# A change to a kernel

A Trainium2 kernel in raw Bass. Each change is traced through the code before it is run; then its result is given, and at the end why.

## The inputs

From the reference program:

~~~python
D_MODEL = 1024
BATCH = 1
SEQ = 1024
DEPTH = 1
DEC_BATCH = 8
DEC_SEQ = 8
PAST_LEN = 1024
PAGE_SIZE = 128
HEAD_DIM = 64
NSA_HEADS = 8
NSA_KV_HEADS = 2
NSA_GROUP = NSA_HEADS // NSA_KV_HEADS
CMP_BLOCK = 32
CMP_STRIDE = 16
CMP_HIDDEN = 2 * HEAD_DIM
SEL_BLOCK = 64
N_SELECT = 16
WINDOW = 512
FOX_HEADS = 8
N_BUCKETS = 32
MAX_DISTANCE = 128
D_FF = 2816
CONV_W = 3
PLE_DIM = 256
Q_BLOCK = 128
ALPHA = (2.0 * DEPTH) ** 0.25
BETA = (8.0 * DEPTH) ** -0.25
LN_EPS = 1e-5
NSA_Q_W = NSA_HEADS * HEAD_DIM
NSA_KV_W = NSA_KV_HEADS * HEAD_DIM
NSA_GATE_W = NSA_HEADS * 3
FOX_W = FOX_HEADS * HEAD_DIM
IN_SPLITS = (NSA_Q_W, 6 * NSA_KV_W, NSA_GATE_W, FOX_W, FOX_W, FOX_W, FOX_HEADS, D_MODEL, D_MODEL)
D_IN = sum(IN_SPLITS)
kernel_name = "hybrid_nsa_fox_decoder_step"
~~~

The reference program's inputs, by name, type and shape:

~~~text
x_prompt: float32 [1, 1024, 1024]
x_sample: float32 [8, 8, 1024]
p_prompt: float32 [1, 1, 1024, 256]
p_sample: float32 [1, 8, 8, 256]
cache_fox_kv: float32 [1, 80, 128, 2, 8, 64]
cache_fox_logf: float32 [1, 80, 128, 8]
cache_nsa_kv: float32 [1, 80, 128, 4, 2, 64]
state_nsa_win: float32 [1, 8, 512, 2, 2, 64]
state_ffn_conv: float32 [1, 8, 2, 2816]
page_table: int32 [8, 8]
w_in: float32 [1, 1024, 4896]
b_forget: float32 [1, 8]
nsa_cmp_pe: float32 [1, 2, 32, 64]
nsa_cmp_w1: float32 [1, 2, 32, 64, 128]
nsa_cmp_w2: float32 [1, 2, 128, 64]
rel_bias: float32 [32, 8]
w_branch_a: float32 [1, 512, 1024]
w_branch_b: float32 [1, 512, 1024]
w_out: float32 [1, 1024, 1024]
ln1_g: float32 [1, 1024]
ln1_b: float32 [1, 1024]
ln2_g: float32 [1, 1024]
ln2_b: float32 [1, 1024]
w_ffn_up: float32 [1, 1024, 2816]
w_ffn_gate: float32 [1, 1024, 2816]
ffn_conv_w: float32 [1, 3, 2816]
ffn_conv_b: float32 [1, 2816]
w_ffn_down: float32 [1, 2816, 1024]
w_ple: float32 [1, 256, 1024]
w_ple_gate: float32 [1, 1024, 1024]
~~~

## The kernel

This version passes the check below. Parts that the changes do not touch are left out, as marked.

~~~python
from contextlib import ExitStack
import concourse.bass as bass
from concourse import mybir
F32 = mybir.dt.float32
I32 = mybir.dt.int32
ALU = mybir.AluOpType
ACT = mybir.ActivationFunctionType
P = 128
D = 1024
KD = D // P
T = 1024
NREQ, TQ = 8, 8
PAST = 1024
PAGE = 128
NPAGE = PAST // PAGE
# ... lines 16 to 19 left out
HD = 64
NG, NKVH = 4, 2
FW = 512
CMP_N = (T - 32) // 16 + 1
WINDOW = 512
# ... lines 25 to 28 left out
ALPHA = 2.0 ** 0.25
# ... lines 30 to 45 left out
class Core:
    def __init__(self, nc, dram, ctx):
        self.nc, self.dram, self.ctx, self.live = nc, dram, ctx, []
        self.ps = ctx.enter_context(nc.psum_tensor("ps", [P, 8, 512], F32))
        self.bank = self.ps[:].rearrange("p b n -> p (b n)")
# ... lines 51 to 58 left out
    def scratch(self, name, shape):
        return self.nc.dram_tensor(name, shape, F32, kind="Internal").ap()
PIECES = ((0, 512), (512, 800), (800, 1312), (1312, W_N))
def project_rows(k, keep, io):
    nc, ps, bank = k.nc, k.ps, k.bank
    with ExitStack() as local:
        def sb(name, shape):
            return local.enter_context(nc.sbuf_tensor(name, shape, F32))
# ... lines 67 to 83 left out
        def _(sp):
# ... lines 85 to 95 left out
            for i, (t0, m) in enumerate(tiles):
                rows = slice(t0, t0 + m)
# ... lines 98 to 171 left out
        def _(act):
# ... lines 173 to 178 left out
            for i, (t0, m) in enumerate(tiles):
# ... lines 180 to 186 left out
                nc.scalar.copy(win_gate[0:m, i % 2, :], ps[0:m, 3, 0:288]).then_inc(win_staged, 1)
# ... lines 188 to 227 left out
def bias_tile(io, h, masked, first, rows, width):
    row = io["bias_rows"][h if isinstance(h, int) else bass.ds(h, 1)]
    return bass.AP(row.tensor, row.offset + (NDIST if masked else 0) + DIST0 + first, [[2 * NDIST - 1, rows], [1, width]])
def load_compressor(eng, io, cw, there):
    for kv in range(2):
        eng.dma_start(cw.w1[:, kv], io["nsa_cmp_w1"][0, kv].rearrange("(l two) d k -> (two d) l k", two=2)).then_inc(there, 16)
        eng.dma_start(cw.w2[:, kv], io["nsa_cmp_w2"][0, kv]).then_inc(there, 16)
        eng.dma_start(cw.pe[:, kv], io["nsa_cmp_pe"][0, kv].rearrange("(l two) d -> (two d) l", two=2), allow_slow_non_contiguous=True).then_inc(there, 16)
COMPRESSOR_DMAS = 6
class Compressor:
    def __init__(self, sb, tag):
# ... lines 239 to 245 stand in the diff
        for l in range(16):
            mm = pe.matmul(out[:, kv:kv + 1], cw.w1[:, kv, l, :], cw.pe[:, kv, l:l + 1], start=(l == 0), stop=(l == 15))
    return mm
def hidden_layer(pe, cw, out):
# ... lines 250 to 256 stand in the diff
    for h in range(2):
        pe.matmul(out[h * HD:(h + 1) * HD, 0:CMP_N], cw.w2[:, 0, :], cw.hid[:, 0, h, :], start=True, stop=True)
    for h in range(2):
        mm = pe.matmul(out[0:CMP_N, HD + h * HD:HD + (h + 1) * HD], cw.hid[:, 1, h, :], cw.w2[:, 1, :], start=True, stop=True)
    return mm
def prepare_prompt(k, keep, io):
    nc, ps, bank = k.nc, k.ps, k.bank
    with ExitStack() as local:
        def sb(name, shape):
            return local.enter_context(nc.sbuf_tensor(name, shape, F32))
# ... lines 267 to 270 left out
        logf_pages, past = sb("logf_pages", [P, NPAGE, NREQ * 8]), sb("past_sums", [NREQ * 8, PAST + NREQ * TQ])
# ... lines 272 to 276 left out
        cw = Compressor(sb, "_p")
        raw = sb("cmp_raw_p", [P, 4, 4, 2, HD])
        wn_in, wf_in, nsa_ready, fox_ready, nsa_saved, fox_saved = k.sems(
            "wn_in", "wf_in", "nsa_ready", "fox_ready", "nsa_saved", "fox_saved")
        (bias_in, z_done, act_done, dve_step, logf_done, logf_stored, logf_turned, logfT_done, table_set,
         table_ready, rev_done, rev_stored, toeplitz_done, sums_done, sums_stored, x_kept) = k.sems(
            "bias_in", "z_done", "act_done", "dve_step", "logf_done", "logf_stored", "logf_turned", "logfT_done",
            "table_set", "table_ready", "rev_done", "rev_stored", "toeplitz_done", "sums_done", "sums_stored", "x_kept")
        (cw_in, raw_in, pb_ready, pb_saved, raw_turned, rawT_a, rawT_b, hid_ready, hid_saved, kcvc_ready,
         kcvc_saved) = k.sems(
            "cw_in", "raw_in", "pb_ready", "pb_saved", "raw_turned", "rawT_a", "rawT_b", "hid_ready", "hid_saved",
            "kcvc_ready", "kcvc_saved")
        (ids_in, pages_in, pages_turned, past_a, past_b, new_in, past_set, past_stored, gates_stored, kept_new) = k.sems(
            "ids_in", "logf_pages_in", "logf_pages_turned", "past_a", "past_b", "new_logf_in", "past_set", "past_stored",
            "gates_stored", "kept_new")
        io["toeplitz_done"] = toeplitz_done
        cache_pages = io["cache_fox_logf"].shape[1]
        w_in = io["w_in"][0].rearrange("(k p) f -> p k f", p=P)
        pieces = split(2 * NDIST, 464)
        block = local.enter_context(nc.Block())
        @block.sync
        def _(sp):
            def nsa_weights(g):
                for kvh in range(NKVH):
                    c = C_NQ + kvh * NG * HD + g * HD
# ... lines 302 to 309 stand in the diff
            bf_row = io["b_forget"]
            nsa_weights(0)
            sp.dma_start(bf[:], bass.AP(bf_row.tensor, 0, [[0, P], [1, 8]])).then_inc(bias_in, 16)
            sp.dma_start(table[0:32, :], io["rel_bias"]).then_inc(bias_in, 16)
            sp.dma_start(onehot[:], io["c_onehot"]).then_inc(bias_in, 16)
            fox_weights(0)
            sp.dma_start(keep.page_ids[:], bass.AP(io["page_table"].tensor, 0, [[NREQ * NPAGE, 1], [1, NREQ * NPAGE]])).then_inc(ids_in, 16)
            load_compressor(sp, io, cw, cw_in)
            src = io["o_nsa_kv"][0:T, 0:256].rearrange("(r q two) (c d) -> r two q c d", q=P, two=2, d=HD)
            for r in range(4):
                for par in range(2):
                    sp.dma_start(raw[:, r, :, par, :], src[r, par]).then_inc(raw_in, 16)
            for g in range(1, NG):
                sp.wait_ge(nsa_ready, g)
                nsa_weights(g)
# ... lines 325 to 354 stand in the diff
            pool.wait_ge(table_set, 1)
            nc.gpsimd.memset(one[:], 1.0).then_inc(table_set, 1)
            pool.wait_ge(table_set, 2)
# ... lines 358 to 363 left out
        def _(pe):
# ... lines 365 to 372 left out
            def nsa(g):
                queries(g, 0, w_nsa, wn_in, 32, nsa_ready, nsa_saved)
# ... lines 375 to 385 left out
            pe.wait_ge(bias_in, 48)
# ... lines 387 to 401 left out
            pe.wait_ge(cw_in, 16 * COMPRESSOR_DMAS)
            pe.wait_ge(logfT_done, 2)
            position_bias(pe, cw, ps[:, 6, :]).then_inc(pb_ready, 1)
            pe.wait_ge(raw_in, 16 * 8)
# ... lines 406 to 410 left out
            pe.wait_ge(rawT_a, 1)
            turn_raw(2)
            nsa(2)
            pe.wait_ge(rawT_b, 1)
            turn_raw(3)
            fox(2)
# ... lines 417 to 425 stand in the diff
            compressed_kv(pe, cw, ps[:, 6, :]).then_inc(kcvc_ready, 1)
            fox(3)
        @block.scalar
        def _(act):
# ... lines 430 to 438 left out
            for n, (s, w_) in enumerate(pieces):
                act.wait_ge(table_ready, n + 1)
                nc.scalar.copy(rev[:, s:s + w_], ps[0:8, 6 + n % 2, 0:w_]).then_inc(rev_done, 1)
# ... lines 442 to 445 left out
            for h in range(8):
                act.dma_start(io["bias_rows"][h], bass.AP(io["rev"].tensor, h * 2 * NDIST, [[0, P], [1, 2 * NDIST]])).then_inc(toeplitz_done, 16)
            for s in range(0, NT, 4):
                m = min(4, NT - s)
                act.wait_ge(logf_turned, s // 4 + 1)
                nc.scalar.copy(logfT[:, s * P:(s + m) * P], ps[0:8, 7 - s // 4 % 2, 0:m * P]).then_inc(logfT_done, 1)
# ... lines 452 to 458 stand in the diff
            for kv in range(2):
                nc.scalar.activation(cw.hid[:, kv].rearrange("p h n -> p (h n)"),
                                     ps[:, 7, kv * 2 * CMP_N:(kv + 1) * 2 * CMP_N], ACT.Gelu_apprx_tanh,
                                     bias=keep.cmp_bias[:, kv:kv + 1]).then_inc(hid_saved, 1)
            act.wait_ge(pages_turned, 1)
            nc.scalar.copy(past[:, 0:512], ps[0:NREQ * 8, 6, :]).then_inc(past_a, 1)
            save(3)
        @block.vector
        def _(dve):
            n = [0]
            def step(ins):
                n[0] += 1
                ins.then_inc(dve_step, 1)
# ... lines 472 to 476 left out
            dve.wait_ge(bias_in, 48)
# ... lines 478 to 496 left out
            dve.wait_ge(pb_ready, 1)
            nc.vector.tensor_copy(keep.cmp_bias[:], ps[:, 6, 0:2]).then_inc(pb_saved, 1)
# ... lines 499 to 505 stand in the diff
            dve.wait_ge(past_a, 1)
            dve.wait_ge(past_b, 1)
            dve.wait_ge(new_in, 16 * NREQ)
            nc.vector.tensor_tensor_scan(past[:, 0:PAST + TQ], one[:].broadcast_to([NREQ * 8, PAST + TQ]), past[:, 0:PAST + TQ], 0.0,
                                         ALU.mult, ALU.subtract).then_inc(past_set, 1)
            dve.wait_ge(past_set, 1)
            nc.vector.tensor_copy(past[:, PAST + TQ:].rearrange("p (b t) -> p b t", t=TQ),
                                  past[:, PAST:PAST + TQ].rearrange("p (o t) -> p o t", o=1).broadcast_to([NREQ * 8, NREQ - 1, TQ])).then_inc(past_set, 1)
            dve.wait_ge(kcvc_ready, 1)
            nc.vector.tensor_copy(keep.kcT[:, 0:CMP_N], ps[:, 6, 0:CMP_N]).then_inc(kcvc_saved, 1)
            nc.vector.tensor_copy(keep.vc[0:CMP_N, :], ps[0:CMP_N, 6, HD:HD + P]).then_inc(kcvc_saved, 1)
# ... lines 517 to 548 left out
def prompt_attention(k, keep, io):
    nc, ps, bank = k.nc, k.ps, k.bank
    with ExitStack() as local:
        def sb(name, shape):
            return local.enter_context(nc.sbuf_tensor(name, shape, F32))
        bias_slc = sb("bias_slc_sb", [P, 2, 2, T])
        bias_win = sb("bias_win_sb", [P, 2, 2, WINDOW + P])
# ... lines 556 to 571 left out
        win_copied, = k.sems("win_copied")
# ... lines 573 to 581 left out
        def _(sp):
            sp.dma_start(causal[:], io["c_causal"]).then_inc(mask_in, 16)
            sp.wait_ge(io["toeplitz_done"], 16 * 8)
            for turn in range(2):
                if turn:
                    sp.wait_ge(logits_done, 2 * pair_no(0, NTP - 1, CMP, 1) + 2)
                for j in range(2):
                    for half in range(2):
                        sp.dma_start(bias_slc[:, half, j, :],
                                     bias_tile(io, half * NG + 2 * turn + j, False, P - T, P, T)).then_inc(slc_in[j], 16)
                if turn:
                    sp.wait_ge(logits_done, 2 * pair_no(0, NTP - 1, WIN, 1) + 2)
                for half in range(2):
                    for j in range(2):
                        sp.dma_start(bias_win[:, half, j, :],
                                     bias_tile(io, half * NG + 2 * turn + j, True, -WINDOW, P, WINDOW + P)).then_inc(win_in, 16)
                if turn:
                    sp.wait_ge(logits_done, 2 * pair_no(0, NTP - 1, FOX, 1) + 2)
                for half in range(2):
                    for j in range(2):
                        row = io["neg_sums"][4 * turn + 2 * j + half:4 * turn + 2 * j + half + 1, :]
                        sp.dma_start(bias_fox[:, half, j, :], bass.AP(row.tensor, row.offset, [[0, P], [1, T]])).then_inc(fox_in, 16)
                if turn == 0:
                    sp.dma_start(io["o_win_sample"][:, 0:WINDOW - TQ, :],
# ... lines 606 to 612 stand in the diff
                wait_for = p.n if p.wide or (p.n and PAIRS[p.n - 1].wide) else p.n - 1
                if wait_for > 0:
                    pe.wait_ge(logits_done, 2 * wait_for)
                pieces = split(p.width)
                for s, w in pieces:
                    cols = slice(p.k0 + s, p.k0 + s + w)
                    for half in range(2):
                        rows = slice(half * HD, (half + 1) * HD)
# ... lines 621 to 678 left out
        def _(dve):
            def logits(p):
# ... lines 681 to 687 left out
                for half in range(2):
# ... lines 689 to 691 left out
                    if p.branch == FOX:
                        first = p.width - P
                        part = nmax[:, p.n % 4, half, 1:2]
# ... lines 695 to 804 left out
        def at(a, *shape):
            n = 1
            for s in shape:
                n *= s
            flat = arena[:, a:a + n]
            if len(shape) == 1:
                return flat
            names = " ".join("abcd"[:len(shape)])
            return flat.rearrange(f"p ({names}) -> p {names}", **{"abcd"[j]: s for j, s in enumerate(shape[:-1])})
# ... lines 814 to 829 left out
        self.sig, self.part = at(31232, 2, 2, 363), at(32684, 2, 363)
# ... lines 831 to 852 left out
NPAIR_R = NREQ // 2
# ... lines 854 to 889 left out
class Ring:
    BANKS = (0, 1, 2)
    def __init__(self):
        self.order = list(ring_entries())
        self.index = {(n, name): e for e, (n, name, _) in enumerate(self.order)}
        self.engine = [e for _, _, e in self.order]
        self.done = [sum(1 for x in self.engine[:i + 1] if x == self.engine[i]) for i in range(len(self.order))]
    def bank(self, n, name):
        return self.BANKS[self.index[n, name] % 3]
class RequestLayout:
    def __init__(self, keep, arena):
        xT = keep.xT[:].rearrange("p c n -> p (c n)")
        def cut(flat):
            spot = [0]
            def at(*shape, to=None):
                n = 1
                for s in shape:
                    n *= s
                if to is not None:
                    spot[0] = to
                part = flat[:, spot[0]:spot[0] + n]
                spot[0] += n
                if len(shape) == 1:
                    return part
                names = " ".join("abcd"[:len(shape)])
                return part.rearrange(f"p ({names}) -> p {names}", **{"abcd"[j]: s for j, s in enumerate(shape[:-1])})
            return at
        at = cut(arena)
        self.w1, self.w2 = at(2, 16, P), at(2, HD)
        self.raw = at(2, 4, 2, 384)
# ... lines 920 to 926 stand in the diff
        self.bias_win, self.win_new = at(WINDOW + TQ), at(P)
        self.fox_new = at(P)
        self.p_slc, self.p_win, self.p_cmp = at(PAST + 64), at(WINDOW + 64), at(64)
        self.pT_win, self.pT_cmp = at(5, P), at(P)
        self.importance, self.pick, self.block_mask, self.block_no, self.overlap = at(17), at(16), at(16), at(16), at(17)
# ... lines 932 to 938 stand in the diff
        at = cut(xT)
        self.values = at(4, 2, FW)
        self.p_fox = at(PAST + 64)
        self.pT_fox = at(9, P)
        self.neg_c = at(PAST + 64)
        self.o_fox = at(FW)
        self.q_fox = at(2, 2, 320)
def merge_weights(sp, at, io, there, e, cols_a, cols_b, cols):
# ... lines 947 to 951 left out
    for h in range(NKVH):
        sp.dma_start(at.w_branch[e][h * HD:(h + 1) * HD, 0], w_a[h][:, :, cols]).then_inc(there[e], 16)
    sp.dma_start(at.w_branch[e][:, 1], w_b[:, :, cols]).then_inc(there[e], 16)
def request_attention(k, keep, io, arena, x_back, m_there):
    nc, ps, bank = k.nc, k.ps, k.bank
    F0, F1, S0, S1, W = 3, 4, 5, 6, 7
    CMP_AT, SLC_NEW, WIN_NEW, IMP_AT, SAME_AT = 0, 64, 128, 0, 32
    N_ = NPAIR_R
    ring = Ring()
    at, ahead = RequestLayout(keep, arena), Layout(keep, arena)
    cache_pages = io["cache_fox_kv"].shape[1]
    k_in, v_in = k.sems(*(f"k_pages{s}_in" for s in range(4))), k.sems(*(f"v_pages{s}_in" for s in range(4)))
    (cw_in, raw_in, slc_v_in, win_in, neg_c_in, const_in, bias_in, filled_in) = k.sems(
        "cw_in_r", "raw_in_r", "slc_v_in", "win_in", "neg_c_in", "const_in_r", "bias_in_r", "filled_in")
    (ring_filled, ring_act, ring_dve, fox_scored, fox_logits, fox_exp, fox_inverse, fox_pv, o_saved,
     slc_ready, slc_logits, slc_exp, cmp_logits, cmp_exp, cmp_inverse,
     win_exp, imp_ready, imp_saved, pick_step, picked, slc_biased, nsa_coef, nsa_pv, nsa_step, nsa_saved, queries_ready,
     neg_c_ready, set_ready) = k.sems(
        "ring_filled", "ring_act", "ring_dve", "fox_scored", "fox_logits", "fox_exp",
        "fox_inverse", "fox_pv", "o_saved", "slc_ready", "slc_logits", "slc_exp",
# ... lines 972 to 985 stand in the diff
                        ids[n, r, p] = sp.value_load(keep.page_ids[0:1, (2 * n + r) * NPAGE + p:(2 * n + r) * NPAGE + p + 1],
                                                     min_val=0, max_val=cache_pages - 1)
            def fox_page(n, r, p, kv):
                return io["cache_fox_kv"][0, bass.ds(ids[n, r, p], 1)].rearrange("o t k h d -> (o t) k (h d)")[:, kv, :]
            def nsa_page(n, r, p):
                return io["cache_nsa_kv"][0, bass.ds(ids[n, r, p], 1)].rearrange("o t k h d -> (o t) (k h d)")
            def keys(n, p):
                if n or p >= 4:
                    sp.wait_ge(ring_filled, ring.index[(n, f"k{p - 4}b") if p >= 4 else (n - 1, f"k{p + 4}b")] + 1)
                for r in range(2):
                    sp.dma_start(at.pages[:, p % 4, r, :], fox_page(n, r, p, 0)).then_inc(k_in[p % 4], 16)
            def values(n, p):
                if n or p >= 4:
# ... lines 999 to 1011 stand in the diff
                sp.dma_start(at.neg_c, io["neg_rows"][n * P:(n + 1) * P, :]).then_inc(neg_c_in, 16)
            def window_and_values(n):
                if n:
                    sp.wait_ge(nsa_pv, n)
                for r in range(2):
                    sp.dma_start(at.win[:, r], io["state_nsa_win"][0, 2 * n + r].rearrange("(j p) k h d -> p j (k h d)", p=P)).then_inc(win_in, 16)
# ... lines 1018 to 1035 stand in the diff
                        keys(n + 1, p)
                window_and_values(n)
                if n + 1 < N_:
                    raw_rows(n + 1)
                    decay(n + 1)
                for p in range(4, NPAGE):
                    values(n, p)
            sp.wait_ge(ring_filled, ring.index[N_ - 1, "hidden1"] + 1)
# ... lines 1044 to 1046 left out
            sp.wait_ge(ring_filled, ring.index[N_ - 1, "out_fox"] + 1)
            sp.dma_start(keep.xT[:].rearrange("p c n -> p (c n)"), io["x_turned"]).then_inc(x_back, 16)
        @block.gpsimd
        def _(pool):
            def queries(n):
                for r in range(2):
                    tok = slice(T + (2 * n + r) * TQ, T + (2 * n + r + 1) * TQ)
                    for h in range(2):
                        rows = slice(h * HD, (h + 1) * HD)
                        nc.gpsimd.tensor_copy(at.q_fox[rows, n % 2, r, :].rearrange("p (c x) -> p c x", c=4)[:, :, h * 8:h * 8 + 8],
                                              keep.qfT[rows, :, tok]).then_inc(queries_ready, 1)
                        nc.gpsimd.tensor_copy(at.q_nsa[rows, n % 2, r, h * 32:(h + 1) * 32].rearrange("p (g t) -> p g t", t=TQ),
                                              keep.qT[rows, :, tok]).then_inc(queries_ready, 1)
# ... lines 1060 to 1068 left out
            pool.dma_start(at.overlap[0:CMP_N, :], io["c_overlap"]).then_inc(const_in, 16)
            for r in range(2):
                half = slice(r * 64, (r + 1) * 64)
# ... lines 1072 to 1083 stand in the diff
                    pool.wait_ge(neg_c_in, 16 * n + 16)
                    nc.gpsimd.tensor_tensor(at.neg_c[:, PAST:PAST + 64], at.neg_c[:, PAST:PAST + 64],
# ... lines 1086 to 1091 stand in the diff
                        for dst, src, w in ((at.slc_new, at.bias_slc, PAST), (at.win_new, at.bias_win, WINDOW)):
                            nc.gpsimd.tensor_copy(dst[half, 56 + 8 * r:64 + 8 * r], src[half, w:w + TQ]).then_inc(set_ready, 1)
                    pool.wait_ge(set_ready, 10)
                else:
                    pool.wait_ge(picked, n)
                    nc.gpsimd.tensor_tensor(at.p_slc[:, 0:PAST].rearrange("p (j n) -> p j n", n=SEL),
# ... lines 1098 to 1104 left out
        def _(pe):
# ... lines 1106 to 1119 left out
            def keys(n, p):
                pe.wait_ge(k_in[p % 4], 32 * (2 * n + p // 4 + 1))
                for r in range(2):
# ... lines 1123 to 1125 left out
                    mm.then_inc(ring_filled, 1)
# ... lines 1127 to 1139 left out
            def fox_new_scores(n):
# ... lines 1141 to 1146 left out
                mm.then_inc(ring_filled, 1)
            def raw_turns(n, kv):
                if kv == 0:
                    pe.wait_ge(raw_in, 256 * (n + 1))
                for par in range(2):
                    for r in range(2):
# ... lines 1153 to 1155 left out
                        mm.then_inc(ring_filled, 1)
            def slc_turns(n):
                for x in range(2):
                    for r in range(2):
# ... lines 1160 to 1162 left out
                        mm.then_inc(ring_filled, 1)
            def win_turns(n):
                pe.wait_ge(win_in, 32 * (n + 1))
                for r in range(2):
# ... lines 1167 to 1169 left out
                    mm.then_inc(ring_filled, 1)
            def prob_turns(n, name, probs, tiles):
# ... lines 1172 to 1174 left out
                mm.then_inc(ring_filled, 1)
            def new_prob_turns(n, name, probs, w):
                b = enter(n, name)
                turn(b, 0, w, probs).then_inc(ring_filled, 1)
# ... lines 1179 to 1189 left out
            def hidden(n, kv):
                if kv == 0:
                    pe.wait_ge(cw_in, 64)
                for par in range(2):
                    for r in range(2):
                        consumed(n, f"raw{kv}{par}{'ab'[r]}")
                b = enter(n, f"hidden{kv}")
# ... lines 1197 to 1203 stand in the diff
                consumed(n, "hidden1")
                b = enter(n, "compressed")
                for r in range(2):
                    for h in range(2):
                        pe.matmul(ps[h * HD:(h + 1) * HD, b, r * 64:r * 64 + CMP_N], at.w2[:, 0, :],
                                  at.hid[:, 0, (2 * r + h) * CMP_N:(2 * r + h + 1) * CMP_N], start=True, stop=True)
# ... lines 1210 to 1213 left out
                mm.then_inc(ring_filled, 1)
# ... lines 1215 to 1226 left out
            def small_scores(n):
# ... lines 1228 to 1234 left out
                mm.then_inc(ring_filled, 1)
            def win_scores(n):
# ... lines 1237 to 1241 left out
                mm.then_inc(ring_filled, 1)
            def out_fox(n):
# ... lines 1244 to 1247 left out
                mm.then_inc(ring_filled, 1)
# ... lines 1249 to 1270 left out
            for n in range(N_ + 1):
# ... lines 1272 to 1305 left out
                if late:
                    pe.wait_ge(nsa_saved, n)
                    b = enter(m, "out_nsa")
                    turn(b, 0, P, at.o_nsa).then_inc(ring_filled, 1)
# ... lines 1310 to 1329 left out
        def _(act):
            def save(n, name, dst, src):
                e = ring.index[n, name]
                assert ring.engine[e] == 0
                act.wait_ge(ring_filled, e + 1)
                nc.scalar.copy(dst, src).then_inc(ring_act, 1)
# ... lines 1336 to 1338 left out
            def tiles(b, m):
                return ps[:, b, 0:m * P].rearrange("p (t q) -> p t q", t=m)
            def raw_rows(n, kv, par):
# ... lines 1342 to 1349 stand in the diff
                act.wait_ge(ring_filled, e + 1)
                nc.scalar.activation(at.hid[:, kv, :], ps[:, ring.bank(n, f"hidden{kv}"), 0:4 * CMP_N], ACT.Gelu_apprx_tanh,
                                     bias=keep.cmp_bias[:, kv:kv + 1]).then_inc(ring_act, 1)
            for n in range(N_ + 1):
                now, late, m = n < N_, n > 0, n - 1
                for p in range(NPAGE):
                    if now:
                        if p >= 2:
                            act.wait_ge(fox_scored, NPAGE * n + p - 1)
# ... lines 1359 to 1361 left out
                    if late and p == 1:
                        act.wait_ge(ring_dve, ring.done[ring.index[m, "win_scores"]])
# ... lines 1364 to 1372 left out
                if now:
                    raw_rows(n, 0, 0)
                    act.wait_ge(fox_logits, 2 * n + 2)
                    exps(at.p_fox, PAST + 64, FOX_C, fox_exp)
                    raw_rows(n, 0, 1)
                    act.wait_ge(fox_scored, NPAGE * (n + 1))
# ... lines 1379 to 1391 left out
        def _(dve):
            def save(n, name, dst, src):
                e = ring.index[n, name]
                assert ring.engine[e] == 1
                dve.wait_ge(ring_filled, e + 1)
                nc.vector.tensor_copy(dst, src).then_inc(ring_dve, 1)
            def logits(dst, scores, bias, low, init, done):
                nc.vector.tensor_tensor_reduce(dst, scores, bias, -1.0, init, ALU.add, ALU.min, low).then_inc(done, 1)
            def raw_rows(n, kv, par):
# ... lines 1401 to 1408 stand in the diff
            fox_low0, fox_low1, slc_low0, slc_low1, win_low, cmp_inv = (at.part[:, j:j + 1] for j in range(6))
            fox_inv = at.coef[:, 3:4]
# ... lines 1411 to 1416 left out
            for n in range(N_ + 1):
                now, late, m = n < N_, n > 0, n - 1
                for p in range(NPAGE):
                    if now:
                        if p >= 2:
                            dve.wait_ge(fox_scored, NPAGE * n + p - 1)
# ... lines 1423 to 1430 left out
                    if late and p == 2:
# ... lines 1432 to 1435 left out
                        if n == 1:
                            dve.wait_ge(const_in, 16 * CONSTS)
# ... lines 1438 to 1443 left out
                    if now and p == 3:
                        e = ring.index[n, "fox_new"]
                        dve.wait_ge(ring_filled, e + 1)
# ... lines 1447 to 1488 left out
                if late:
                    dve.wait_ge(ring_filled, ring.index[m, "out_nsa"] + 1)
                    src = ps[:, ring.bank(m, "out_nsa"), 0:P].rearrange("p (r k g t) -> p k g r t", r=2, k=2, t=TQ)
                    for h in range(2):
                        rows = slice(h * HD, (h + 1) * HD)
                        ins = nc.vector.tensor_copy(keep.qT[rows, :, T + 16 * m:T + 16 * n].rearrange("p g (r t) -> p g r t", r=2), src[rows, h])
                    ins.then_inc(ring_dve, 1)
                if now:
# ... lines 1497 to 1527 left out
                    for r in range(2):
                        for h in range(2):
                            rows = slice(h * HD, (h + 1) * HD)
                            view = bank[rows, b * 512:b * 512 + 4 * 144].rearrange("p (c x) -> p c x", x=144)
                            ins = nc.vector.tensor_copy(keep.qfT[rows, :, T + 16 * n + 8 * r:T + 16 * n + 8 * r + 8],
                                                        view[:, :, r * 64 + 8 * h:r * 64 + 8 * h + 8])
                    ins.then_inc(ring_dve, 1)
def trunk(k, keep, io, arena, x_back, m_there):
    nc, ps, bank = k.nc, k.ps, k.bank
    x = keep.xT
    with ExitStack() as local:
        def sb(name, shape):
            return local.enter_context(nc.sbuf_tensor(name, shape, F32))
        at = Layout(keep, arena)
# ... lines 1542 to 1631 left out
        def _(pe):
            def turn(i, src, normed, turned, saved):
                t0, m = TILES[i]
                pe.wait_ge(normed, i + 1)
                for h in range(2):
                    if i:
                        pe.wait_ge(saved, 2 * (i - 1) + h + 1)
                    for j in range(4):
                        c = 4 * h + j
                        ins = pe.transpose(ps[:, 6 + h, j * P:j * P + m], src[0:m, c * P:(c + 1) * P], keep.ident[0:m, 0:m])
# ... lines 1642 to 1800 left out
        def _(act):
# ... lines 1802 to 1805 left out
            def save(i, gain, shift, turned, saved):
                t0, m = TILES[i]
                for h in range(2):
                    act.wait_ge(turned, 2 * i + h + 1)
                    for j in range(4):
                        c = 4 * h + j
                        ins = nc.scalar.activation(x[:, c, t0:t0 + m], ps[:, 6 + h, j * P:j * P + m], ACT.Identity,
# ... lines 1813 to 1891 left out
        def _(dve):
            def evacuate(i, slot, product, evacuated, folded):
                t0, m = TILES[i]
                for n in range(2):
# ... lines 1896 to 1898 left out
                    ins = nc.vector.scalar_tensor_tensor(out=r, in0=r, scalar=ALPHA, in1=ps[0:m, b, :], op0=ALU.mult, op1=ALU.add)
# ... lines 1900 to 1938 left out
            def convolve(c2, j):
# ... lines 1940 to 1949 left out
                for rows, c in parts:
                    ins = nc.vector.tensor_scalar(c, rows[0], at.cur[e][:, 0:1], at.cur[e][:, 3:4], ALU.mult, ALU.add)
                ins.then_inc(conv_step, 1)
                dve.wait_ge(conv_step, base + 1)
                for rows, c in parts:
                    ins = nc.vector.scalar_tensor_tensor(out=c, in0=rows[1], scalar=at.cur[e][:, 1:2], in1=c, op0=ALU.mult, op1=ALU.add)
                ins.then_inc(conv_step, 1)
                dve.wait_ge(conv_step, base + 2)
                for rows, c in parts:
                    ins = nc.vector.scalar_tensor_tensor(out=c, in0=rows[2], scalar=at.cur[e][:, 2:3], in1=c, op0=ALU.mult, op1=ALU.add)
# ... lines 1960 to 2005 left out
        def _(pool):
# ... lines 2007 to 2063 left out
            for dst, row in ((at.gain2, io["ln2_g"][0]), (at.shift2, io["ln2_b"][0])):
                pool.dma_start(dst, bass.AP(row.tensor, row.offset, [[0, P], [1, D]])).then_inc(gb2_in, 16)
# ... lines 2066 to 2074 left out
def hybrid_nsa_fox_step(nc, io):
    with ExitStack() as ctx:
        k = Core(nc, io, ctx)
        keep = Keep()
        io["rev"] = k.scratch("rev_dram", (8, 2 * NDIST))
        io["bias_rows"] = k.scratch("bias_rows", (8, P, 2 * NDIST))
        io["neg_sums"] = k.scratch("neg_sums", (8, T))
# ... lines 2082 to 2087 stand in the diff
        keep.ident = sb(ctx, "ident", [P, P])
        keep.gates = sb(ctx, "gates", [P, NT, 24])
        keep.xT = sb(ctx, "xT", [P, KD, RP])
        keep.qT = sb(ctx, "qT", [P, NG, R])
        keep.qfT = sb(ctx, "qfT", [P, 4, R])
        keep.newT = sb(ctx, "newT", [P, 6, NREQ * TQ])
        keep.v_new = sb(ctx, "v_new", [64, FW + 2 * P])
        keep.gates_r = sb(ctx, "gates_r", [P, NREQ // 2, 3])
        keep.cmp_bias = sb(ctx, "cmp_bias", [P, 2])
        keep.page_ids = ctx.enter_context(nc.sbuf_tensor("page_ids", [1, NREQ * NPAGE], I32))
# ... lines 2098 to 2139 left out
    return dict(c_onehot=onehot.reshape(33, 2 * NDIST), c_ident=ident, c_causal=causal, c_newmask=newmask,
                c_overlap=overlap, c_same=same, c_spread=spread, c_block=block)
# ... lines 2142 to 2144 left out
def kernel(**inputs):
# ... lines 2146 to 2149 left out
    def rows(a, b, n):
# ... lines 2151 to 2160 left out
    for name, shape in _OUTS:
# ... lines 2162 to 2174 left out
~~~

## The check

Each version is built for the chip and then run in the instruction-level simulator with its race detector on. The run must end, and the outputs must be finite and agree with the reference within bounds. A version can fail by a data race, a semaphore race, a deadlock, NaN or inf, wrong values, a read of memory that it has not written, or a refusal by the build. The simulator fills memory that was never written with NaN and refuses most reads of bytes that still belong to an earlier tile.

## Change 1, to the kernel above

~~~diff
--- before.py
+++ after.py
@@ -239,7 +239,7 @@
         self.w1 = sb("cmp_w1" + tag, [P, 2, 16, P])
         self.w2 = sb("cmp_w2" + tag, [P, 2, HD])
         self.pe = sb("cmp_pe" + tag, [P, 2, 16])
-        self.rawT = sb("cmp_rawT" + tag, [P, 4, 512])
+        self.rawT = sb("cmp_rawT" + tag, [P, 4, 8, 64])
         self.hid = sb("cmp_hid" + tag, [P, 2, 2, CMP_N])
 def position_bias(pe, cw, out):
     for kv in range(2):
@@ -250,7 +250,7 @@
     for kv in range(2):
         for l in range(16):
             mm = pe.matmul(out[:, kv * 2 * CMP_N:(kv + 1) * 2 * CMP_N].rearrange("p (h n) -> p h n", h=2),
-                           cw.w1[:, kv, l, :], cw.rawT[:, 2 * kv:2 * kv + 2, l:l + 8 * (CMP_N - 1) + 1:8],
+                           cw.w1[:, kv, l, :], cw.rawT[:, 2 * kv:2 * kv + 2, l % 8, l // 8:l // 8 + CMP_N],
                            start=(l == 0), stop=(l == 15))
     return mm
 def compressed_kv(pe, cw, out):
@@ -302,8 +302,9 @@
                     sp.dma_start(w_nsa[:, :, kvh * HD:(kvh + 1) * HD], w_in[:, :, c:c + HD]).then_inc(wn_in, 16)
             def fox_weights(g):
                 sp.dma_start(w_fox[:], w_in[:, :, C_FQ + g * P:C_FQ + (g + 1) * P]).then_inc(wf_in, 16)
-            def forget_pages(b):
-                for p in range(NPAGE):
+            pages = [(b, p) for b in range(NREQ) for p in range(NPAGE)]
+            def forget_pages(part):
+                for b, p in pages[11 * part:11 * part + 11]:
                     page = sp.value_load(keep.page_ids[0:1, b * NPAGE + p:b * NPAGE + p + 1], min_val=0, max_val=cache_pages - 1)
                     sp.dma_start(logf_pages[:, p, b * 8:(b + 1) * 8],
                                  io["cache_fox_logf"][0, bass.ds(page, 1)].rearrange("o t h -> (o t) h")).then_inc(pages_in, 16)
@@ -325,30 +326,28 @@
                 if g == 1:
                     sp.wait_ge(logf_done, 1)
                     sp.dma_start(io["o_logf"].rearrange("(i p) h -> p i h", p=P), logf[:]).then_inc(logf_stored, 16)
+                if g == 1:
+                    sp.wait_ge(ids_in, 16)
+                forget_pages(2 * g - 2)
                 sp.wait_ge(fox_ready, g)
                 fox_weights(g)
                 if g == 1:
                     sp.dma_start(io["x_turned"], keep.xT[:].rearrange("p c n -> p (c n)")).then_inc(x_kept, 16)
                     sp.wait_ge(act_done, 3)
                     sp.dma_start(io["gate_rows"], keep.gates[0:64, NTP, :]).then_inc(gates_stored, 16)
-                    sp.wait_ge(ids_in, 16)
                     sp.wait_ge(logf_stored, 16)
                     for b in range(NREQ):
                         sp.dma_start(past[b * 8:(b + 1) * 8, PAST:PAST + TQ],
                                      bass.AP(io["o_logf"].tensor, (T + b * TQ) * 8, [[1, 8], [8, TQ]]), allow_slow_non_contiguous=True).then_inc(new_in, 16)
-                if g < 3:
-                    for b in range(4 * g - 4, 4 * g):
-                        forget_pages(b)
+                forget_pages(2 * g - 1)
             sp.wait_ge(sums_done, 1)
             sp.dma_start(io["neg_sums"], neg_c[:]).then_inc(sums_stored, 16)
             sp.wait_ge(past_set, 2)
-            rows = io["neg_rows"].rearrange("(b t) n -> b t n", t=TQ)
-            for t in range(TQ):
-                sp.dma_start(rows[:, t, :], past[:]).then_inc(past_stored, 16)
+            sp.dma_start(io["neg_past"], past[:]).then_inc(past_stored, 16)
             sp.wait_ge(sums_stored, 16)
             sp.wait_ge(x_kept, 16)
             sp.wait_ge(gates_stored, 16)
-            sp.wait_ge(past_stored, 16 * TQ)
+            sp.wait_ge(past_stored, 16)
         @block.gpsimd
         def _(pool):
             nc.gpsimd.memset(table[32:33, :], NEG).then_inc(table_set, 1)
@@ -417,9 +416,9 @@
             pe.wait_ge(rawT_a, 2)
             pe.wait_ge(rawT_b, 2)
             hidden_layer(pe, cw, ps[:, 7, :]).then_inc(hid_ready, 1)
+            nsa(3)
             pe.wait_ge(pages_in, 16 * NREQ * NPAGE)
             turn_logf(0, 6)
-            nsa(3)
             pe.wait_ge(hid_saved, 2)
             turn_logf(1, 7)
             pe.wait_ge(past_a, 1)
@@ -452,7 +451,7 @@
             save(1)
             for c in (0, 2):
                 act.wait_ge(raw_turned, c + 1)
-                nc.scalar.copy(cw.rawT[:, c, :], ps[:, 7, :]).then_inc(rawT_a, 1)
+                nc.scalar.copy(cw.rawT[:, c].rearrange("p f m -> p m f"), ps[:, 7, :].rearrange("p (m f) -> p m f", f=8)).then_inc(rawT_a, 1)
             save(2)
             act.wait_ge(hid_ready, 1)
             act.wait_ge(pb_saved, 1)
@@ -499,7 +498,7 @@
             save(1)
             for c in (1, 3):
                 dve.wait_ge(raw_turned, c + 1)
-                nc.vector.tensor_copy(cw.rawT[:, c, :], ps[:, 6, :]).then_inc(rawT_b, 1)
+                nc.vector.tensor_copy(cw.rawT[:, c].rearrange("p f m -> p m f"), ps[:, 6, :].rearrange("p (m f) -> p m f", f=8)).then_inc(rawT_b, 1)
             save(2)
             dve.wait_ge(pages_turned, 2)
             nc.vector.tensor_copy(past[:, 512:PAST], ps[0:NREQ * 8, 7, :]).then_inc(past_b, 1)
@@ -606,7 +605,18 @@
                                  io["state_nsa_win"][0].rearrange("b t k h d -> b t (k h d)")[:, TQ:WINDOW, :]).then_inc(win_copied, 16)
                     sp.dma_start(io["o_win_sample"][:, WINDOW - TQ:WINDOW, :],
                                  io["o_win_rows"][T:R, :].rearrange("(b t) c -> b t c", t=TQ)).then_inc(win_copied, 16)
-            sp.wait_ge(win_copied, 32)
+            for r in range(2):
+                for h in range(8):
+                    sp.dma_start(keep.gates_r[r * 64 + h * 8:r * 64 + h * 8 + 8, :, :],
+                                 bass.AP(io["gate_rows"].tensor, r * TQ * 24 + h * 3,
+                                         [[24, TQ], [24 * 2 * TQ, NREQ // 2], [1, 3]])).then_inc(win_copied, 16)
+            keep.first_ids = {(0, r, p): sp.value_load(keep.page_ids[0:1, r * NPAGE + p:r * NPAGE + p + 1], min_val=0,
+                                                       max_val=io["cache_fox_kv"].shape[1] - 1)
+                              for r in range(2) for p in range(NPAGE)}
+            rows = io["neg_rows"].rearrange("(b t) n -> b t n", t=TQ)
+            for t in range(TQ):
+                sp.dma_start(rows[:, t, :], io["neg_past"]).then_inc(win_copied, 16)
+            sp.wait_ge(win_copied, 16 * 26)
         @block.tensor
         def _(pe):
             def scores(p):
@@ -920,7 +930,7 @@
         self.v_slc = at(2, NPAGE, P)
         self.win = at(2, 4, 2 * P)
         self.slcT, self.winT = at(2, PAST), at(2, WINDOW)
-        self.rawT_k = at(4, 512)
+        self.rawT_k = at(4, 8, 64)
         self.hid = at(2, 4 * CMP_N)
         self.kcT, self.vc = at(2, 64), at(2, P)
         self.bias_slc, self.slc_new = at(PAST + TQ), at(P)
@@ -932,7 +942,7 @@
         self.nmax, self.part, self.sums, self.coef = at(4), at(6), at(4), at(4)
         self.pages = at(4, 2, FW, to=25088)
         self.kT = at(2, 2, 4, P)
-        self.rawT_v = at(4, 512, to=29184)
+        self.rawT_v = at(4, 8, 64, to=29184)
         self.pT_slc = at(9, P)
         self.same, self.o_nsa = at(P), at(P)
         self.q_nsa = at(2, 2, 64)
@@ -972,14 +982,14 @@
         "cmp_logits", "cmp_exp", "cmp_inverse", "win_exp", "imp_ready", "imp_saved", "pick_step",
         "picked", "slc_biased", "nsa_coef", "nsa_pv", "nsa_step", "out_nsa_saved", "queries_ready", "neg_c_ready", "set_ready")
     used = (ring_act, ring_dve)
-    CONSTS, BIASES = 5, 32 + 16
+    CONSTS, BIASES = 5, 32
     CMP_C, SLC_C, WIN_C, FOX_C = 0, 1, 2, 3
     def first_of(n):
         return 56 - 16 * n
     with nc.Block() as block:
         @block.sync
         def _(sp):
-            ids = {}
+            ids = dict(keep.first_ids)
             def page_ids(n):
                 for r in range(2):
                     for p in range(NPAGE):
@@ -999,13 +1009,14 @@
                     sp.wait_ge(fox_pv, 2 * n + (p >= 4))
                 for r in range(2):
                     sp.dma_start(at.values[:, p % 4, r, :], fox_page(n, r, p, 1)).then_inc(v_in[p % 4], 16)
+            def raw_page(n, r, p):
+                sp.dma_start(at.raw[(p % 2) * 64:(p % 2) * 64 + 64, r, p // 2, :, :],
+                             nsa_page(n, r, p)[:, 0:384].rearrange("(q two) c -> q two c", two=2)).then_inc(raw_in, 16)
             def raw_rows(n):
-                if n:
-                    sp.wait_ge(ring_filled, ring.index[n - 1, "slc1b"] + 1)
+                sp.wait_ge(ring_filled, ring.index[n - 1, "slc1b"] + 1)
                 for r in range(2):
                     for p in range(NPAGE):
-                        sp.dma_start(at.raw[(p % 2) * 64:(p % 2) * 64 + 64, r, p // 2, :, :],
-                                     nsa_page(n, r, p)[:, 0:384].rearrange("(q two) c -> q two c", two=2)).then_inc(raw_in, 16)
+                        raw_page(n, r, p)
             def decay(n):
                 if n:
                     sp.wait_ge(fox_logits, 2 * n)
@@ -1018,18 +1029,24 @@
                 for r in range(2):
                     for p in range(NPAGE):
                         sp.dma_start(at.v_slc[:, r, p, :], nsa_page(n, r, p)[:, 384:512]).then_inc(slc_v_in, 16)
-            page_ids(0)
             for p in range(4):
                 keys(0, p)
             decay(0)
-            raw_rows(0)
-            for kv in range(2):
-                sp.dma_start(at.w1[:, kv], io["nsa_cmp_w1"][0, kv].rearrange("(l two) d k -> (two d) l k", two=2)).then_inc(cw_in, 16)
-                sp.dma_start(at.w2[:, kv], io["nsa_cmp_w2"][0, kv]).then_inc(cw_in, 16)
             for n in range(N_):
                 for p in range(4, NPAGE):
                     keys(n, p)
-                    values(n, p - 4)
+                    if n:
+                        values(n, p - 4)
+                    else:
+                        for x in range(2):
+                            raw_page(0, x, p - 4)
+                            raw_page(0, x, p)
+                if n == 0:
+                    for p in range(4):
+                        values(0, p)
+                    for kv in range(2):
+                        sp.dma_start(at.w1[:, kv], io["nsa_cmp_w1"][0, kv].rearrange("(l two) d k -> (two d) l k", two=2)).then_inc(cw_in, 16)
+                        sp.dma_start(at.w2[:, kv], io["nsa_cmp_w2"][0, kv]).then_inc(cw_in, 16)
                 if n + 1 < N_:
                     page_ids(n + 1)
                     for p in range(4):
@@ -1072,12 +1089,6 @@
                 pool.dma_start(at.same[half, half], io["c_same"]).then_inc(const_in, 16)
                 pool.dma_start(at.block_no[half, :], io["c_block"]).then_inc(const_in, 16)
                 pool.dma_start(at.fox_new[half, 56 + 8 * r:64 + 8 * r], io["c_newmask"]).then_inc(filled_in, 16)
-                for h in range(8):
-                    rows = slice(r * 64 + h * 8, r * 64 + h * 8 + 8)
-                    pool.dma_start(at.bias_slc[rows, :], bias_tile(io, h, 0, -PAST, TQ, PAST + TQ)).then_inc(bias_in, 16)
-                    pool.dma_start(at.bias_win[rows, :], bias_tile(io, h, 1, -WINDOW, TQ, WINDOW + TQ)).then_inc(bias_in, 16)
-                    pool.dma_start(keep.gates_r[rows, :, :], bass.AP(io["gate_rows"].tensor, r * TQ * 24 + h * 3,
-                                                                     [[24, TQ], [24 * 2 * TQ, N_], [1, 3]])).then_inc(bias_in, 16)
             pool.wait_ge(filled_in, 32)
             for n in range(N_ + 1):
                 if n < N_:
@@ -1086,6 +1097,12 @@
                                             at.fox_new[:, first_of(n):first_of(n) + 64], ALU.add).then_inc(neg_c_ready, 1)
                     pool.wait_ge(neg_c_ready, n + 1)
                 if n == 0:
+                    pool.wait_ge(fox_logits, 1)
+                    for r in range(2):
+                        for h in range(8):
+                            rows = slice(r * 64 + h * 8, r * 64 + h * 8 + 8)
+                            pool.dma_start(at.bias_slc[rows, :], bias_tile(io, h, 0, -PAST, TQ, PAST + TQ)).then_inc(bias_in, 16)
+                            pool.dma_start(at.bias_win[rows, :], bias_tile(io, h, 1, -WINDOW, TQ, WINDOW + TQ)).then_inc(bias_in, 16)
                     pool.wait_ge(bias_in, 16 * BIASES)
                     for r in range(2):
                         half = slice(r * 64, (r + 1) * 64)
@@ -1197,7 +1214,7 @@
                 rawT = at.rawT_v if kv else at.rawT_k
                 for l in range(16):
                     mm = pe.matmul(ps[:, b, 0:4 * CMP_N].rearrange("p (x n) -> p x n", x=4), at.w1[:, kv, l, :],
-                                   rawT[:, :, l:l + 8 * (CMP_N - 1) + 1:8], start=(l == 0), stop=(l == 15))
+                                   rawT[:, :, l % 8, l // 8:l // 8 + CMP_N], start=(l == 0), stop=(l == 15))
                 mm.then_inc(ring_filled, 1)
             def compressed(n):
                 consumed(n, "hidden0")
@@ -1342,8 +1359,8 @@
                 name = f"raw{kv}{par}a"
                 act.wait_ge(ring_filled, ring.index[n, name] + 1)
                 for h in range(2):
-                    ins = nc.scalar.copy((at.rawT_v if kv else at.rawT_k)[par * HD:(par + 1) * HD, h, :],
-                                         ps[h * HD:(h + 1) * HD, ring.bank(n, name), :])
+                    ins = nc.scalar.copy((at.rawT_v if kv else at.rawT_k)[par * HD:(par + 1) * HD, h].rearrange("p f m -> p m f"),
+                                         ps[h * HD:(h + 1) * HD, ring.bank(n, name), :].rearrange("p (m f) -> p m f", f=8))
                 ins.then_inc(ring_act, 1)
             def gelu(n, kv):
                 e = ring.index[n, f"hidden{kv}"]
@@ -1401,8 +1418,8 @@
                 name = f"raw{kv}{par}b"
                 dve.wait_ge(ring_filled, ring.index[n, name] + 1)
                 for h in range(2):
-                    ins = nc.vector.tensor_copy((at.rawT_v if kv else at.rawT_k)[par * HD:(par + 1) * HD, 2 + h, :],
-                                                ps[h * HD:(h + 1) * HD, ring.bank(n, name), :])
+                    ins = nc.vector.tensor_copy((at.rawT_v if kv else at.rawT_k)[par * HD:(par + 1) * HD, 2 + h].rearrange("p f m -> p m f"),
+                                                ps[h * HD:(h + 1) * HD, ring.bank(n, name), :].rearrange("p (m f) -> p m f", f=8))
                 ins.then_inc(ring_dve, 1)
             def low_of(j):
                 return at.nmax[:, j:j + 1]
@@ -2082,6 +2099,7 @@
         io["x1_rows"] = k.scratch("x1_rows", (R, D))
         io["x_turned"] = k.scratch("x_turned", (P, KD * RP))
         io["gate_rows"] = k.scratch("gate_rows", (NREQ * TQ, 24))
+        io["neg_past"] = k.scratch("neg_past", (NREQ * 8, PAST + NREQ * TQ))
         io["neg_rows"] = k.scratch("neg_rows", (NREQ * 8 * TQ, PAST + NREQ * TQ))
         def sb(stack, name, shape):
             return stack.enter_context(nc.sbuf_tensor(name, shape, F32))
~~~

### Trace

1. Hunks in order.
 - `Compressor.rawT` becomes [P,4,8,64], and `hidden_layer` slices it as `l % 8`, `l // 8:l // 8 + CMP_N`.
 - `forget_pages` becomes parts of 11 pages (`pages_in`, `logf_pages`), and the `ids_in` wait moves up.
 - `past` goes to the new DRAM `neg_past`; `past_stored` is awaited at 16.
 - PE runs `nsa(3)` before the `pages_in` wait.
 - ACT and DVE permute their copies into `rawT` (banks 7 and 6).
 - `prompt_attention` on SP adds 16 `gates_r` loads, 16 value loads and 8 copies `neg_past` to `neg_rows`; `win_copied` is awaited at 16*26.
 - `rawT_k`, `rawT_v` are reshaped; `BIASES` becomes 32; `ids` starts from `keep.first_ids`.
 - `raw_page` is split out; raw, value and compressor loads for n = 0 are reordered.
 - The Pool bias loads move behind `fox_logits`; `gates_r` loads leave Pool.
 - The ring's raw copies and matmul slices are permuted; `neg_past` is declared.

2. Does the new layout hold the same numbers? `CMP_N` = (1024-32)//16+1 = 63. The old column was l + 8n for n = 0..62; with column = 8m + f, f = l % 8 and m = n + l//8. For l = 0, m runs 0..62; for l = 7, f = 7 and m 0..62; for l = 15, f = 7 and m 1..63. The slice end is 1+63 = 64, exactly the dim. The writer views PSUM as `"p (m f) -> p m f", f=8`, 64 by 8, and the destination `"p f m -> p m f"` as 64 by 8. Element 8m+f lands at [f, m]. Same value, same bounds.

3. Are these operands legal? The moving operand is [P,2,63] or, in the ring, [P,4,63] = 252 columns, below 512. The copies go from PSUM to fp32 SBUF with three dims, partitions in dim 0, later steps of 1 and 64 elements inside the row. The Trainium skill requires partitions from dim 0 alone, and these patterns obey. `at(4, 8, 64)` takes names "abc" with sizes a=4, b=8; total 2048 as before, so `to=29184` neighbours stay put. Every one of the 512 columns is written.

4. Do the page parts cover everything? `pages` has 64 entries. g = 1 issues parts 0 and 1 (0..21), g = 2 parts 2 and 3 (22..43), g = 3 parts 4 and 5 (44..54, 55..63). Total 64 DMAs, so `pages_in` reaches 1024 = 16*8*8. The first `value_load` of `page_ids` follows `sp.wait_ge(ids_in, 16)` in g = 1; later parts follow on the same queue. No gap.

5. Can SP and PE block each other at g = 3? SP's last parts need `nsa_ready` 3 and `fox_ready` 3, produced by `nsa(2)` and `fox(2)`, both before `hidden_layer` on PE. `nsa(3)` needs the weights issued after `nsa_ready` 3, before `forget_pages(4)`. Saves that it may need are `save(2)` on ACT and DVE, placed before the `hid_ready` and `pages_turned` waits. `save(3)` on ACT comes after `past_a`, but PE needs nothing from it before `turn_logf`. No cycle. `turn_logf(0, 6)` writes bank 6 after `rawT_b` 2; `turn_logf(1, 7)` keeps `hid_saved` 2. The body of `queries` is left out; the printed call passes 0 as its second argument, with nothing showing banks 6 or 7.

6. Who writes `neg_past` before it is read? SP stores `past[:]`, [64,1088], after `past_set` 2 into a (64, 1088) scratch, and waits `past_stored` 16. The Trainium skill states that a full increment means the data has landed. The read is in a later block on SP itself. `rows[:, t, :]` is 64 by 1088, eight trips fill 512 rows. `win_copied` counts 2 + 16 + 8 = 26, awaited in full before the block ends, so `decay` reads finished rows. Only the final total is waited for in the printed lines, so no partial count is trusted.

7. Is `gates_r` complete and ordered? Trips r = 0, h = 0 (rows 0..7) to r = 1, h = 7 (rows 120..127) cover 128 partitions; the pattern [24,8],[384,4],[1,3] matches `[8, 4, 3]`. `gate_rows` was stored and `gates_stored` awaited in the earlier block. `keep.gates_r` is a tensor of its own in `ctx`, so no attention buffer shares it. The final `win_copied` wait replaces the removed part of `bias_in`.

8. Do the saved ids survive? The 16 value loads are on SP, and `ids` is used by SP too. Total loads stay 64 in the prompt plus 64 for requests; the first two requests' 16 merely occur sooner. The keys `(0, r, p)` match `ids[n, r, p]`. Between these loads and the first `keys(0, p)` SP performs only waits and DMAs in the printed lines. The register allocator across blocks is not printed.

9. Does n = 0 of the request loop still get fed? `keys(0, 4..7)` wait for `k0b`..`k3b` only. After each, `raw_page(0, x, p-4)` and `raw_page(0, x, p)` give pages 0,4 / 1,5 / 2,6 / 3,7 for two requests: 16 DMAs, `raw_in` 256 as `raw_turns(0)` needs. Could the ring need raw before `k3b`? ACT's first `raw_rows(n, 0, 0)` stands after its whole page loop, so key pages come first. Then `values(0, 0..3)` have no wait, and four weight loads bring `cw_in` to 64. `values(0, 4..7)` still come later behind `fox_pv`. For n = 1, `raw_rows(1)` keeps its `slc1b` wait, and is never called with 0. Closed.

10. Can Pool's new `wait_ge(fox_logits, 1)` starve its own producer? DVE's first fox logits need key scores and `neg_c`. Pool has already issued the `neg_c` add and waited `neg_c_ready` 1. The scores need `queries(0)`; its call lies in left-out lines, and if it stood after this wait the kernel would stop. The printed lines show no such placement: `queries` is defined ahead of the constants and the n loop. The `slc_new` and `win_new` copies serve later phases. Bias DMAs number 2*8*2 = 32, matching `BIASES`; `set_ready` increments are unchanged. Pool then waits 512 before reading. `bias_rows` was finished before the earlier block read it.

11. Weighing: no count, bound or order fails. The riskiest new access is the `neg_past` to `neg_rows` copy with its later read, closed by `sp.wait_ge(past_stored, 16)` and `sp.wait_ge(win_copied, 16 * 26)`. What remains open is Pool's new wait against the unseen `queries(0)` call and the registers held over a block. The forecast is a pass, with a hang as the main alternative.

Verdict before the run: it passes the check (chance of passing: 83 in 100).

### Result

The version passed the check. It also gave the right result on a Trainium2 chip.

## Why change 1 passed

A near version failed with a data race:

~~~text
RaceCondition: Single-core race (core 0)
WRITE(bias_win_sb) without proper synchronization with prior op READ(past_sums) that updates past_stored to 128, but this WRITE only waited on past_stored >= 0. Both are SDMA packets (numbered per (queue, engine) ring, over the whole run, in the order their producers registered them): prior is packets on HWDGE queue of SP (qSPDynamicHW) engines 0,1,2,3,4,5,6,7,8,9,10,11,12,13,14,15 (#163 on engine 0); current is packets on HWDGE queue of SP (qSPDynamicHW) engines 0,1,2,3,4,5,6,7,8,9,10,11,12,13,14,15 (#169 on engine 0): the two DMAs spray these bytes over their engines differently (or the simu [cut]
[cut]
~~~

From that version to this one:

~~~diff
--- before.py
+++ after.py
@@ -290,5 +290,5 @@
             "ids_in", "logf_pages_in", "logf_pages_turned", "past_a", "past_b", "new_logf_in", "past_set", "past_stored",
             "gates_stored", "kept_new")
-        io["toeplitz_done"], io["past_stored"] = toeplitz_done, past_stored
+        io["toeplitz_done"] = toeplitz_done
         cache_pages = io["cache_fox_logf"].shape[1]
         w_in = io["w_in"][0].rearrange("(k p) f -> p k f", p=P)
@@ -344,10 +344,9 @@
             sp.dma_start(io["neg_sums"], neg_c[:]).then_inc(sums_stored, 16)
             sp.wait_ge(past_set, 2)
-            rows = io["neg_rows"].rearrange("(b t) n -> b t n", t=TQ)
-            for t in range(TQ):
-                sp.dma_start(rows[:, t, :], past[:]).then_inc(past_stored, 16)
+            sp.dma_start(io["neg_past"], past[:]).then_inc(past_stored, 16)
             sp.wait_ge(sums_stored, 16)
             sp.wait_ge(x_kept, 16)
             sp.wait_ge(gates_stored, 16)
+            sp.wait_ge(past_stored, 16)
         @block.gpsimd
         def _(pool):
@@ -615,6 +614,8 @@
                                                        max_val=io["cache_fox_kv"].shape[1] - 1)
                               for r in range(2) for p in range(NPAGE)}
-            sp.wait_ge(win_copied, 16 * 18)
-            sp.wait_ge(io["past_stored"], 16 * TQ)
+            rows = io["neg_rows"].rearrange("(b t) n -> b t n", t=TQ)
+            for t in range(TQ):
+                sp.dma_start(rows[:, t, :], io["neg_past"]).then_inc(win_copied, 16)
+            sp.wait_ge(win_copied, 16 * 26)
         @block.tensor
         def _(pe):
@@ -2099,4 +2100,5 @@
         io["x_turned"] = k.scratch("x_turned", (P, KD * RP))
         io["gate_rows"] = k.scratch("gate_rows", (NREQ * TQ, 24))
+        io["neg_past"] = k.scratch("neg_past", (NREQ * 8, PAST + NREQ * TQ))
         io["neg_rows"] = k.scratch("neg_rows", (NREQ * 8 * TQ, PAST + NREQ * TQ))
         def sb(stack, name, shape):
~~~

It could most easily break at the end of `prepare_prompt`, where SP's store of `past[:]` may still be reading SBUF when that function's local tensors are released and `prompt_attention` allocates its own. The closing line is `sp.wait_ge(past_stored, 16)` inside `prepare_prompt`'s block, called the first block here. It follows the one store `sp.dma_start(io["neg_past"], past[:]).then_inc(past_stored, 16)`.

The near version kept the eight stores of `past[:]` to `neg_rows` in the first block and waited `sp.wait_ge(io["past_stored"], 16 * TQ)` only at the end of `prompt_attention`'s SP body. The message gives the result: WRITE(`bias_win_sb`) against READ(`past_sums`), with `past_stored` reaching 128 = 8 × 16 while the write had waited on 0. Both are on SP's queue. The message, before it is cut, gives as a reason that the two DMAs spray these bytes over their engines differently. The Trainium skill's DMA page says that nothing orders DMAs across the 16 engines and that the full semaphore count is what shows completion. That the two tensors share bytes follows from the message; the layout is not printed.

Here only one DMA read of `past_sums` remains and it is awaited. The eight copies are taken later from the DRAM `neg_past`, whose bytes no SBUF tensor reuses, and `sp.wait_ge(win_copied, 16 * 26)` covers them: 2 + 16 + 8 = 26. Before the change the same protection was `sp.wait_ge(past_stored, 16 * TQ)` in the first block.

The trace in hindsight. The forecast was right. Step 6 decided it: it found `past_stored` awaited at 16 in the first block and `win_copied` at 26 increments. Its reason was only partly the real one. It used the wait to show that `neg_past` is written before it is read, and did not ask whether `past_sums` is free before `prompt_attention` overwrites its bytes, which is the race the near version met. Steps 5 and 10 rested on left-out lines: the body behind `nsa`, and the place of the `queries(0)` call. Step 8 left the registers held across blocks open. The pass settles these for the simulator run, and the correct result on the chip for the run made there.

To carry over. When a change moves or splits a DMA that reads a block-local SBUF tensor, check that its completion wait still stands before that tensor's scope ends, not only before the data it stored is read. A later DMA on the same queue may move those bytes on another engine, and then the queue does not order it behind the first; the wait does.
